# A change to a kernel

A Trainium2 kernel in raw Bass. Each change is traced through the code before it is run; then its result is given, and at the end why.

## The inputs

From the reference program:

~~~python
D_MODEL = 1024
BATCH = 1
SEQ = 256
DEPTH = 4
N_MIXERS = 3
PLE_DIM = 256
D_FF = 2816
EPS = 1e-6
HG_HEADS = 8
HG_DK = D_MODEL // HG_HEADS
HG_DV = D_MODEL // HG_HEADS
HG_CHUNK = 64
ML_HEADS = 4
ML_DQK = D_MODEL // 2 // ML_HEADS
ML_DV = D_MODEL // ML_HEADS
ML_CHUNK = 64
ML_GATE_CAP = 15.0
SW_HEADS = 16
SW_KV_HEADS = 4
SW_GROUP = SW_HEADS // SW_KV_HEADS
SW_HD = 64
WINDOW = 128
SW_BLOCK = 128
N_A = (DEPTH + 2) // 3
N_B = (DEPTH + 1) // 3
N_C = DEPTH // 3
DEPTH_2 = 1
HEAD_DIM = 64
BRANCH_WIDTH = D_MODEL // 2
A_GROUPS = ((128, 1), (512, 4), (2048, 16))
A_HEADS = BRANCH_WIDTH // HEAD_DIM
B_HEADS = BRANCH_WIDTH // HEAD_DIM
B_KV_HEADS = B_HEADS // 4
M_HEADS = 4
M_HEAD_DIM = BRANCH_WIDTH // M_HEADS
N_MEM = 256
GRID_W = 64
ROPE_THETA = 10000.0
Q_BLOCK = 128
NORM_EPS = 1e-6
NEG_INF = -1e30
N_BRANCHES = 3
A_QKV = 3 * len(A_GROUPS) * A_HEADS * HEAD_DIM
B_Q = B_HEADS * HEAD_DIM
B_KV = B_KV_HEADS * HEAD_DIM
M_Q = M_HEADS * M_HEAD_DIM
def setup_inputs(seed=0):
    out = dict(first_inputs(seed))
    for name, value in second_inputs(seed + 1).items():
        if name != "x":
            out[name + "_2"] = value
    return out
def setup_inputs(seed=0):
    import zlib
    import numpy as np
    out = dict(_drawn_inputs(seed))
    spreads = {}
    factors = {'hg_g_norm': 3.362,
     'ml_norm': 6.156,
     'sw_q_norm': 8.0,
     'sw_k_norm': 8.0,
     'sw_sinks': 117.573,
     'b_merge_2': 3.172,
     'q_norm_2': 3.883,
     'k_norm_2': 14.668,
     'g_mem_2': 9.524,
     'w_br_a_2': 3.67,
     'g_post_2': 5.481}
    for name, (base, spread) in spreads.items():
        noise = np.random.default_rng([zlib.crc32(name.encode()), seed]).standard_normal(out[name].shape)
        drawn = base * np.exp(spread * noise) if base else spread * noise
        out[name] = __import__('jax').numpy.asarray(drawn.astype(out[name].dtype))
    for name, factor in factors.items():
        out[name] = (out[name] * factor).astype(out[name].dtype)
    return out
~~~

## The kernel

This version passes the check below. Parts that the changes do not touch are left out, as marked.

~~~python
from contextlib import ExitStack
import numpy as np
import concourse.bass as bass
from concourse import mybir
F32 = mybir.dt.float32
F32R = mybir.dt.float32r
U8 = mybir.dt.uint8
ALU = mybir.AluOpType
ACT = mybir.ActivationFunctionType
AX_X = mybir.AxisListType.X
P = 128
T = 256
TB = T // P
D_MODEL = 1024
# ... lines 15 to 36 left out
UNIT = 2048
RAW = 4
SPLIT = 3
BANKS = 4
# ... lines 41 to 44 left out
KINDS = {
    "ffn": dict(units=HCH + STEPS, banks=HCH, norms=1, resid=KC, hidden=HCH, acc=1),
    "ple": dict(units=5, banks=4, norms=1, resid=KC, ple=1),
    "hg": dict(units=20, banks=20, norms=1, resid=KC, hg=1, wide=2),
    "ml": dict(units=16, banks=16, norms=1, resid=KC, ml=1, wide=2),
    "sw": dict(units=10, banks=10, norms=1, resid=KC, sw=1),
    "second": dict(units=55, banks=49, norms=1, resid=KC, second=1, wide=5),
# ... lines 52 to 282 left out
def build(nc, phases, x_t, p_t, mem_t, weights, smalls_d, post_rows, c_common, c_levels, c_swa, c_second, out):
    begin = starts(phases)
    NU = begin[-1]["units"]
    with ExitStack() as ctx:
# ... lines 287 to 302 left out
        rcol = sb("rcol", [P, 4])
# ... lines 304 to 309 left out
        S = sb("scratch", [P, 18176])
# ... lines 311 to 318 left out
        def chunks(at, n, t=T):
# ... lines 320 to 327 left out
        weights_used = sem("weights_used")
        bank_read = sem("bank_read")
        wide_block = sem("wide_block")
# ... lines 331 to 365 left out
        def at(i, what):
            return begin[i].get(what, 0)
# ... lines 368 to 372 left out
        def bank(e, ring=BANKS):
            return ps[:, e % ring, :]
        def pair_of(e, ring=BANKS):
            return bank(e, ring).rearrange("p (c t) -> p c t", c=2)
# ... lines 377 to 399 left out
        def norm_bank(i):
            return bank(at(i, "banks") + 3) if phases[i][0] == "ple" else ps[:, 7, :]
# ... lines 402 to 411 left out
        FFN_T = [chunks(UNIT + T + 2 * T * i, 2) for i in range(2)]
# ... lines 413 to 417 left out
        HG_V = S[:, 3 * UNIT:4 * UNIT].rearrange("p (b f) -> p b f", b=TB)
# ... lines 419 to 436 left out
        ATT_SW = (ATT_2[0] + [S[:, 0:1024]], ATT_2[1])
# ... lines 438 to 478 left out
        def quad_groups(Q, K, V, pairs, window):
            out = []
            for quad in range(pairs):
                for n in range(TB):
                    k0 = P if window and n == 0 else 0
                    g = dict(slots=4, width=256, k0=k0, scale=HD ** -0.5, scores=[], values=[], quad=quad, n=n)
                    for hh in range(4):
# ... lines 486 to 489 left out
                        g["scores"].append((slot * 256 + k0, T - k0, Q[r, c, n * P:(n + 1) * P], K[r, quad // 2, keys]))
# ... lines 491 to 494 left out
        def memory_groups():
            out = []
            for n in range(TB):
                g = dict(slots=4, width=256, k0=0, scale=P ** -0.5, scores=[], values=[], n=n)
                for h in range(M_HEADS):
                    g["scores"].append((h * 256, 256, SE_QM[:, h, n * P:(n + 1) * P], SE_KM[:, h, :]))
# ... lines 501 to 504 left out
        def dilated_groups(half):
            out = []
            QA, KA, VA = SE_A[half]
            for hp in range(2):
                for n in range(TB):
                    g = dict(slots=2, width=512, k0=0, scale=HD ** -0.5, scores=[], values=[], masked=True, hp=hp, n=n)
                    own_block = slice(n * P, (n + 1) * P)
                    for a, col, keys in ((0, 0, slice(0, T)), (1, 256, own_block), (2, 384, own_block)):
                        for h in range(2):
                            r, c = head_half(h), 2 * a + hp
                            g["scores"].append((512 * h + col, keys.stop - keys.start, QA[r, c, own_block], KA[r, c, keys]))
# ... lines 516 to 530 left out
        ATT = "scores bias exp probs turned pt out taken"
        own = []
        for i, (kind, _) in enumerate(phases):
            names = {"hg": "lbdiff lbexp sig forget qsilu qk blank diag level masked copied o sq sums logs rs gate prod",
                     "ml": "wif gates lin soft row cols ucol bcast arg exp scores w num den guard gexp nrm h sq sums rs done gate prod",
                     "sw": "sq sums rs qk",
                     "second": "xfinal memhi memready memsq memsum memsums memrs memcols sq sums rs x rot swapped roped gate gated mhi mlo merge merged high low post fsq fin frs turned vturn rows"
# ... lines 538 to 571 left out
        def _(pool):
# ... lines 573 to 587 left out
            for i, (kind, layer) in enumerate(phases):
# ... lines 589 to 591 left out
                elif kind == "hg":
                    pool.wait_ge(weights_used, at(i, "units") + 1)
# ... lines 594 to 605 left out
        def _(pe):
# ... lines 607 to 611 left out
            def project(n, e, a, operand_ready=None, by=1, ring=BANKS, besides={}, order=range(KC)):
                pe.wait_ge(weights_split, n + 1)
                pe.wait_ge(bank_read, e + 1 + BANKS - ring)
                for place, k in enumerate(order):
                    if place in besides:
                        besides[place]()
                    if operand_ready:
                        pe.wait_ge(operand_ready[0], operand_ready[1] + place // by + 1)
                    for half in range(2):
                        wc = slice(k * 256 + half * P, k * 256 + (half + 1) * P)
                        for j, (l, r) in enumerate(passes(n % SPLIT, a, k, wc, slice(0, T), True)):
                            last = nc.tensor.matmul(bank(e, ring)[:, half * T:(half + 1) * T], l, r,
                                                    start=(place == 0 and j == 0 and half == 0),
                                                    stop=(place == KC - 1 and j == 2), skip_group_check=True)
                last.then_inc(weights_used, 1)
            def project_tokens(n, e, a, ring=BANKS, besides={}):
                pe.wait_ge(weights_split, n + 1)
                pe.wait_ge(bank_read, e + 1 + BANKS - ring)
                for b in range(TB):
                    for k in range(KC):
                        if k % 2 == 0 and 4 * b + k // 2 in besides:
                            besides[4 * b + k // 2]()
                        wc = slice(k * 256, (k + 1) * 256)
                        for j, (l, r) in enumerate(passes(n % SPLIT, a, k, wc, slice(b * P, (b + 1) * P), False)):
                            last = nc.tensor.matmul(bank(e, ring)[:, b * T:(b + 1) * T], l, r,
                                                    start=(k == 0 and j == 0), stop=(k == KC - 1 and j == 2))
                last.then_inc(weights_used, 1)
            def project_wide(n, e, a, part, ring=BANKS, besides={}, operand_ready=None):
                pe.wait_ge(weights_split, n + 1)
                for b in range(TB):
                    if part == 0:
                        pe.wait_ge(bank_read, e + b + 1 + BANKS - ring)
                    for place in range(4):
                        k = 4 * part + place
                        if 4 * b + place in besides:
                            besides[4 * b + place]()
# ... lines 648 to 650 left out
                        for j, (l, r) in enumerate(passes(n % SPLIT, a, k, wc, slice(b * P, (b + 1) * P), False)):
                            last = nc.tensor.matmul(bank(e + b, ring), l, r, start=(k == 0 and j == 0),
                                                    stop=(k == KC - 1 and j == 2))
                    if part == 1 and b == 0:
                        last.then_inc(wide_block, 1)
                last.then_inc(weights_used, 1)
            def rows(n, a, slot, first, last_unit, cleared=None, finished=None):
# ... lines 658 to 669 left out
                last.then_inc(weights_used, 1)
# ... lines 671 to 691 left out
            def ffn(i):
                n0, e0, h0 = at(i, "units"), at(i, "banks"), at(i, "hidden")
                x0 = KC * i
                def up(j, operand_ready=None, parts=False):
# ... lines 696 to 710 left out
                    last.then_inc(weights_used, 1)
                def up_in_rows(j):
# ... lines 713 to 726 left out
                    last.then_inc(weights_used, 1)
# ... lines 728 to 740 left out
                def first_down():
# ... lines 742 to 749 left out
                    last.then_inc(weights_used, 1)
                def down(d):
# ... lines 752 to 764 left out
                    last.then_inc(weights_used, 1)
# ... lines 766 to 777 left out
            def ple(i):
# ... lines 779 to 782 left out
                project(n0 + 1, e0, XG, (xg_ready, x0), besides={6: lambda: norm_sums(i)}, order=arrival(i))
                project(n0 + 2, e0 + 1, XG)
                project(n0 + 3, e0 + 2, XG)
                pe.wait_ge(rstd_ready, i + 1)
                if phases[i + 1:i + 2] == [("second", 0)]:
                    pe.wait_ge(own[i + 1]["memrs"], 1)
                    project(n0 + 4, e0 + 3, XG)
# ... lines 790 to 793 left out
                for half in range(2):
                    if half:
                        pe.wait_ge(bank_read, e0 + 2 + 5)
                    for k in range(KC):
                        wc = slice(k * 256 + half * P, k * 256 + (half + 1) * P)
                        for j, (l, r) in enumerate(passes(n % SPLIT, XG, k, wc, slice(0, T), True)):
                            last = nc.tensor.matmul(bank(e0 + 3 - half)[:, half * T:(half + 1) * T], l, r,
                                                    start=(k == 0 and j == 0), stop=(k == KC - 1 and j == 2),
                                                    skip_group_check=True)
                    last.then_inc(weights_used if half else ple_half, 1)
            def mixer_head(i):
                n0, e0 = at(i, "units"), at(i, "banks")
                project(n0, e0, XG, (xg_ready, KC * i), order=arrival(i))
                project(n0 + 1, e0 + 1, XG)
                norm_sums(i)
                project(n0 + 2, e0 + 2, XG)
                token_columns(i)
                project(n0 + 3, e0 + 3, XG)
            def w_out(i, n, e):
                for u in range(4):
                    project(n + u, e + u, MO, (mo_ready, 4 * rcols(i)) if u == 0 else None, by=2)
            def w_out_by_halves(i, n, e):
                ready = 4 * rcols(i)
                for part in range(2):
                    for u in range(2):
# ... lines 819 to 821 left out
                        for k in range(4 * part, 4 * part + 4):
                            if u == 0:
                                pe.wait_ge(mo_ready, ready + k // 2 + 1)
                            for half in range(2):
                                wc = slice(k * 256 + half * P, k * 256 + (half + 1) * P)
                                for j, (l, r) in enumerate(passes((n + u) % SPLIT, MO, k, wc, slice(0, T), True)):
                                    last = nc.tensor.matmul(bank(e + u)[:, half * T:(half + 1) * T], l, r,
                                                            start=(k == 0 and j == 0 and half == 0),
                                                            stop=(k == KC - 1 and j == 2), skip_group_check=True)
                        if part == 1:
                            last.then_inc(weights_used, 1)
                for u in range(2, 4):
                    project(n + u, e + u, MO)
            def hg(i):
# ... lines 836 to 838 left out
                for u in range(4, 8):
                    project(n0 + u, e0 + u, XG)
                def diagonal():
                    pe.wait_ge(bank_read, e0 + 8 + 4)
                    pe.wait_ge(m["forget"], 4)
# ... lines 844 to 880 left out
                def outputs():
# ... lines 882 to 884 left out
                    for h in range(HG_HEADS):
                        o = ps[:, 4 + h // 2, (h % 2) * T:(h % 2 + 1) * T]
                        v = HG_V[:, :, h * P:(h + 1) * P]
# ... lines 888 to 903 left out
                project_wide(n0 + 8, e0 + 8, XG, 0, ring=2)
                diagonal()
                level(0)
                project_wide(n0 + 9, e0 + 8, XG, 1, ring=2)
                level(1)
                project_wide(n0 + 10, e0 + 10, XG, 0, ring=2, besides={5: lambda: level(2)})
                project_wide(n0 + 11, e0 + 10, XG, 1, ring=2, besides={2: lambda: level(3)})
                level(4)
                project(n0 + 12, e0 + 12, XG, ring=2, besides={5: lambda: level(5)})
                project(n0 + 13, e0 + 13, XG, ring=2, besides={2: lambda: level(6), 6: across})
                project(n0 + 14, e0 + 14, XG, ring=2,
                        besides={2: outputs, 3: lambda: both_sums(0), 6: lambda: both_sums(2)})
                project(n0 + 15, e0 + 15, XG, ring=2)
                pe.wait_ge(m["logs"], 4)
                w_out_by_halves(i, n0 + 16, e0 + 16)
            def ml(i):
# ... lines 920 to 939 left out
                for h in range(ML_HEADS):
                    nc.tensor.matmul(ps[:, h, 0:T], ML_K[:, h, 0:P], ML_Q[:, h, :], start=True, stop=True)
                    nc.tensor.matmul(ps[:, h, T:T + P], ML_K[:, h, P:T], ML_Q[:, h, P:T],
                                     start=True, stop=True).then_inc(m["scores"], 1)
# ... lines 944 to 972 left out
                for u in range(8, 12):
                    project(n0 + u, e0 + u, XG)
                w_out(i, n0 + 12, e0 + 12)
            def group_steps(g0, groups):
                def scores(g):
                    if g >= len(groups):
                        return
                    pe.wait_ge(att["exp"], g0 + g)
                    if "ready" in groups[g]:
                        pe.wait_ge(*groups[g]["ready"])
                    for col, n, q, k in groups[g]["scores"]:
                        last = nc.tensor.matmul(ps[:, 3 + col // 512, col % 512:col % 512 + n], q, k, start=True, stop=True)
                    last.then_inc(att["scores"], 1)
# ... lines 986 to 1007 left out
                return scores, turn, values
            def attention(g0, groups, bufs):
                PR, PT = bufs
                def scores(g):
                    if g >= len(groups):
                        return
                    G = groups[g]
                    first_bank = 2 * ((g + 1) % 2) if g else 6
                    if g >= 2:
                        pe.wait_ge(att["exp"], g0 + g - 1)
                    for s in range(G["slots"]):
                        head = grouped_head(2 * G["quad"] + s % 2, s // 2)
                        o = ps[:, first_bank + s // 2, s % 2 * 256 + G["k0"]:(s % 2 + 1) * 256]
                        for j, (slope, distance) in enumerate(sw_bias(head, G["k0"])):
                            nc.tensor.matmul(o, slope, distance, start=(s % 2 == 0 and j == 0), stop=False,
                                             skip_group_check=True)
                    if "ready" in G:
                        pe.wait_ge(*G["ready"])
                    for at_, n, q, k in G["scores"]:
                        o = ps[:, first_bank + at_ // 512, at_ % 512:at_ % 512 + n]
                        last = nc.tensor.matmul(o, q, k, start=False, stop=True, skip_group_check=True)
                    last.then_inc(att["scores"], 1)
# ... lines 1030 to 1049 left out
                return scores, turn, values
            def sw(i):
# ... lines 1052 to 1061 left out
                project(n0 + 4, e0 + 4, XG)
# ... lines 1063 to 1065 left out
                scores, turn, values = attention(att_before(i), groups, ATT_SW)
                def first_scores():
                    pe.wait_ge(m["rs"], 4)
                    pe.wait_ge(phase_consts, 16)
                    scores(0)
                    sums(4)
                pe.wait_ge(bank_read, e0 + 4 + 4)
                project_tokens(n0 + 5, e0 + 5, XG, besides={5: first_scores, 6: lambda: scores(1)})
                pe.wait_ge(bank_read, e0 + 6 + 4)
                for g in range(7):
                    scores(g + 2)
# ... lines 1077 to 1080 left out
                def w_out_part(u, chunks_):
# ... lines 1082 to 1085 left out
                    for k in chunks_:
                        if u == 0:
                            pe.wait_ge(mo_ready, 4 * rcols(i) + k // 2 + 1)
                        for half in range(2):
                            wc = slice(k * 256 + half * P, k * 256 + (half + 1) * P)
                            for j, (l, r) in enumerate(passes(n % SPLIT, MO, k, wc, slice(0, T), True)):
                                last = nc.tensor.matmul(bank(e)[:, half * T:(half + 1) * T], l, r,
                                                        start=(k == 0 and j == 0 and half == 0),
                                                        stop=(k == KC - 1 and j == 2), skip_group_check=True)
                    if chunks_[-1] == KC - 1:
                        last.then_inc(weights_used, 1)
# ... lines 1097 to 1104 left out
                for u in range(2, 4):
                    project(n0 + 6 + u, e0 + 8 + u, MO)
# ... lines 1107 to 1109 left out
            def second(i):
                m = own[i]
                n0, e0 = at(i, "units"), at(i, "banks")
                project(n0, e0, MO, (m["memready"], 0))
                project(n0 + 1, e0 + 1, MO)
                norm_sums(i)
                pe.wait_ge(m["memrs"], 1)
                for b in range(TB):
                    last = nc.tensor.matmul(ps[:, 4, T + b:T + b + 1], SE_RMEM[0:1, b * P:(b + 1) * P], ones[0:1, 0:1],
                                            start=True, stop=True)
                last.then_inc(m["memcols"], 1)
                project_wide(n0 + 2, e0 + 2, MO, 0)
                token_columns(i)
                project_wide(n0 + 3, e0 + 2, MO, 1)
                project(n0 + 4, e0 + 4, XG, (xg_ready, KC * i))
                project(n0 + 5, e0 + 5, XG)
                project(n0 + 6, e0 + 6, XG)
                def flat(v):
                    return v.rearrange("p c t -> p (c t)")
                def b_sums():
                    for p in range(3):
                        pe.wait_ge(m["sq"], p + 1)
                        n = SE_B[p].shape[1]
                        nc.tensor.matmul(ps[:, 5 + p, 0:n * T], halves, flat(SE_SQ[:, 2 * p:2 * p + n]),
                                         start=True, stop=True).then_inc(m["sums"], 1)
                    for b in range(TB):
                        last = nc.tensor.transpose(ps[:, 4, b * P:(b + 1) * P], SE_KVB[:, 1, b * P:(b + 1) * P], ident)
                    last.then_inc(m["vturn"], 1)
                def b_rotations():
                    for p in range(3):
# ... lines 1140 to 1146 stand in the diff
                for G in first[2:]:
                    G["ready"] = (m["roped"], 3)
                for half in range(2):
                    u0 = 9 + 9 * half
                    groups = dilated_groups(0) if half else first
                    scores, turn, values = group_steps(att_before(i, 2 * half), groups)
                    if not half:
                        scores(0)
                    first_scores = group_steps(att_before(i, 2 + half), dilated_groups(half))[0]
                    for u in range(9):
                        n, e = n0 + u0 + u, e0 + u0 + u
                        if u < 6:
                            project(n, e, XG, ring=2, besides={2: b_rotations} if u + half == 0 else {})
                        elif u < 8:
                            project_wide(n, e - u % 2, XG, u % 2, ring=2)
                        else:
                            project_tokens(n, e, XG, ring=2)
                        if u == 7:
# ... lines 1165 to 1178 stand in the diff
                    for u in range(4):
                        if br == 0 and u == 1:
                            pe.wait_ge(bank_read, e0 + 33 + 4)
                        project(n + u, e + u, XG)
                    if br == 0:
                        banks_clear(att_before(i, 4))
                    pe.wait_ge(m["mlo"], br + 1)
                    rows(n + 4, MO, 4 * (br % 2), True, False, cleared=(m["merged"], 4 * br - 3, 1) if br else None)
                    rows(n + 5, MO, 4 * (br % 2) + 2, False, True, finished=m["rows"])
                    n, e = n + 6, e + 4
                def turn_x(u):
                    pe.wait_ge(m["merged"], 9 + u)
                    for c in (2 * u, 2 * u + 1):
                        for r in range(RES):
                            cols = slice(r // 2 * T + c % 2 * P, r // 2 * T + (c % 2 + 1) * P)
                            last = nc.tensor.matmul(ps[head_half(r), 4 + u, cols], token_order(x[:, c])[:, r], ident,
                                                    start=True, stop=True)
                    last.then_inc(m["turned"], 1)
                project_wide(n, e, XG, 0, operand_ready=m["low"], besides={1: lambda: turn_x(0), 2: lambda: turn_x(1)})
                project_wide(n + 1, e, XG, 1, operand_ready=m["low"])
                project_wide(n + 2, e + 2, XG, 0)
                project_wide(n + 3, e + 2, XG, 1)
                turn_x(2)
                turn_x(3)
            pe.wait_ge(idle_operand, 1)
            for _ in range(IDLE_STEPS):
# ... lines 1205 to 1209 left out
        def _(act):
            def high(m):
                if m >= NU:
                    return
                act.wait_ge(raw_full[m % RAW], 16 * (m // RAW + 1))
                if m >= SPLIT:
                    act.wait_ge(weights_used, m + 1 - SPLIT)
                nc.scalar.copy(w_hi[:, m % SPLIT, :], raw[:, m % RAW, :]).then_inc(weights_hi, 1)
            def norm(i, early, besides=None):
# ... lines 1219 to 1223 left out
                if i == 0:
                    high(SPLIT - 1)
                high(early)
                if besides and i:
                    besides()
# ... lines 1229 to 1234 left out
                if besides and i == 0:
                    besides()
# ... lines 1237 to 1241 left out
            def ffn(i):
                n0, e0, h0 = at(i, "units"), at(i, "banks"), at(i, "hidden")
                def small(j):
                    act.wait_ge(weights_used, n0 + j + 1)
# ... lines 1246 to 1251 left out
                for j in range(HCH):
                    if 1 < j < HCH - 1:
                        small(j)
                    if j:
                        high(n0 + j + SPLIT)
                    gate = FFN_T[j % 2][:, 0]
                    act.wait_ge(up_scaled, h0 + j + 1)
                    nc.scalar.activation(gate, gate, ACT.Silu).then_inc(silu_ready, 1)
# ... lines 1260 to 1263 left out
                for d in range(STEPS):
                    high(n0 + HCH + d + SPLIT)
# ... lines 1266 to 1271 left out
            def ple(i):
# ... lines 1273 to 1279 left out
                if to_second:
                    nc.scalar.activation(SE_RMEM, SE_RMEM, ACT.Exp, scale=-0.5).then_inc(own[i + 1]["memrs"], 1)
                    for u in range(4):
                        if u < 3:
                            high(n0 + 1 + u + SPLIT)
# ... lines 1285 to 1287 left out
                        if u == 3:
                            high(n0 + 1 + u + SPLIT)
# ... lines 1290 to 1292 left out
                def operand_high(part, *chunks_):
                    act.wait_ge(ple_added, 5 * at(i, "ple") + part + 1)
                    for c in chunks_:
                        nc.scalar.activation(operands(i + 1)[0][0][:, c], x[:, c], ACT.Copy,
                                             scale=gain(next_gain(i + 1), c)).then_inc(x_updated, 1)
                for u in range(3):
                    act.wait_ge(bank_read, e0 + u + 5)
                    sigmoid(PLE_T[:, 2 * u:2 * u + 2])
                    high(n0 + 1 + u + SPLIT)
# ... lines 1302 to 1304 left out
                high(n0 + 4 + SPLIT)
# ... lines 1306 to 1309 left out
            def gates_out(i, m, unit, e, value, func):
                for u in range(4):
                    if u < 3:
                        high(unit + u + SPLIT)
                    act.wait_ge(bank_read, e + u + 5)
                    pair = value[:, 2 * u:2 * u + 2]
                    nc.scalar.activation(pair, pair, func).then_inc(m["gate"], 1)
                    act.wait_ge(m["prod"], u + 1)
                    nc.scalar.copy(mo_hi[:, 2 * u:2 * u + 2], OUT[:, 2 * u:2 * u + 2]).then_inc(mo_high, 1)
                    if u == 3:
                        high(unit + u + SPLIT)
                for u in range(4, 8):
                    high(unit + u + SPLIT)
            def hg(i):
                m = own[i]
                n0, e0 = at(i, "units"), at(i, "banks")
                if phases[i][1] > 0:
                    act.wait_ge(m["lbdiff"], 1)
                    nc.scalar.activation(tiny[:, 16:48], tiny[:, 16:48], ACT.Exp).then_inc(m["lbexp"], 1)
                norm(i, n0 + SPLIT)
                for u in range(4):
                    act.wait_ge(bank_read, e0 + u + 5)
                    k, f = HG_K[:, 2 * u:2 * u + 2], HG_F[:, 2 * u:2 * u + 2]
                    nc.scalar.activation(f, k, ACT.Sigmoid)
                    nc.scalar.activation(k, k, ACT.Sigmoid, scale=-1.0).then_inc(m["sig"], 1)
                    if u:
                        high(n0 + u + SPLIT)
                for u in range(4, 8):
                    high(n0 + u + SPLIT)
# ... lines 1339 to 1346 stand in the diff
                    act.wait_ge(m["level"], 2 * l + 2)
                    A = ps[:, level_bank(l):level_bank(l) + 2, :].rearrange("p b (g t) -> p (b g) t", t=HD)
                    for n in range(P // (2 * w)):
                        s = slice(2 * w * n, 2 * w * n + w)
                        ins = nc.scalar.copy(HG_AT[s, :, s.stop:s.stop + w], A[s, :, n * w:(n + 1) * w])
                    ins.then_inc(m["copied"], 1)
                def gate(u):
                    act.wait_ge(bank_read, e0 + 12 + u + 5)
                    pair = HG_GATE[:, 2 * u:2 * u + 2]
                    nc.scalar.activation(pair, pair, ACT.Silu).then_inc(m["gate"], 1)
                def logs():
                    for p in range(4):
                        act.wait_ge(m["sums"], p + 1)
                        ins = nc.scalar.activation(HG_RS[:, 2 * p:2 * p + 2].rearrange("p c t -> p (c t)"),
                                                   ps[:, 2 + p % 2, :], ACT.Ln, bias=EPSB, scale=1.0 / P)
                        ins.then_inc(m["logs"], 1)
                def root(p):
                    act.wait_ge(m["logs"], p + 1)
                    r = HG_RS[:, 2 * p:2 * p + 2]
                    nc.scalar.activation(r, r, ACT.Exp, scale=-0.5).then_inc(m["rs"], 1)
                def operand(u):
                    act.wait_ge(m["prod"], u + 1)
                    nc.scalar.copy(mo_hi[:, 2 * u:2 * u + 2], OUT[:, 2 * u:2 * u + 2]).then_inc(mo_high, 1)
                copy_rectangles(4)
                copy_rectangles(5)
                gate(0)
                high(n0 + 12 + SPLIT)
# ... lines 1374 to 1378 left out
                gate(1)
                high(n0 + 13 + SPLIT)
# ... lines 1381 to 1387 left out
                high(n0 + 14 + SPLIT)
# ... lines 1389 to 1392 left out
                gate(2)
                gate(3)
                operand(2)
                operand(3)
                high(n0 + 15 + SPLIT)
                for u in range(16, 20):
                    high(n0 + u + SPLIT)
            def ml(i):
# ... lines 1401 to 1403 left out
                for u in range(1, 8):
                    high(n0 + u + SPLIT)
# ... lines 1406 to 1430 left out
            def group_steps(g0, groups):
                def exps(g):
# ... lines 1433 to 1438 left out
                    scores = ps[:, 3:5, :].rearrange("p b t -> p (b t)")
                    for s in range(G["slots"]):
                        part = slice(s * G["width"], (s + 1) * G["width"])
                        p = SE_P[:, part]
                        last = nc.scalar.activation(p, p if "masked" in G else scores[:, part], ACT.Exp, bias=t[:, 4 + s:5 + s],
# ... lines 1444 to 1482 left out
            def sw(i):
# ... lines 1484 to 1504 left out
                for p in range(4):
                    square(p)
                    if p:
                        high(n0 + p + SPLIT)
# ... lines 1509 to 1523 left out
                high(n0 + 4 + SPLIT)
                copies(7)
                operand(3)
                high(n0 + 5 + SPLIT)
                for u in range(4):
                    high(n0 + 6 + u + SPLIT)
            def second(i):
# ... lines 1531 to 1533 left out
                for u in range(1, 4):
                    high(n0 + u + SPLIT)
                for p in range(3):
# ... lines 1537 to 1539 left out
                    high(n0 + 4 + p + SPLIT)
# ... lines 1541 to 1549 left out
                high(n0 + 7 + SPLIT)
                high(n0 + 8 + SPLIT)
                for half in range(2):
# ... lines 1553 to 1555 left out
                    for u in range(9):
                        high(n0 + 9 + 9 * half + u + SPLIT)
# ... lines 1558 to 1562 left out
                def fill(br):
                    if br == 2:
                        act.wait_ge(weights_used, n0 + 39)
# ... lines 1566 to 1568 left out
                for u in range(6):
                    high(n0 + 27 + u + SPLIT)
                    act.wait_ge(bank_read, e0 + 27 + u + 5)
                    t = SE_GATE[u % 2]
                    nc.scalar.activation(t, t, ACT.Silu).then_inc(m["gate"], 1)
# ... lines 1574 to 1579 left out
                for br in range(3):
                    for u in range(4):
                        high(n + u + SPLIT)
# ... lines 1583 to 1589 left out
                    high(n + 4 + SPLIT)
                    if br == 2:
                        for u in range(4):
                            act.wait_ge(m["merged"], 8 + u + 1)
                            nc.scalar.copy(xg_hi[:, 2 * u:2 * u + 2], SE_MERGED[:, 2 * u:2 * u + 2]).then_inc(m["high"], 1)
                    high(n + 5 + SPLIT)
                    n, e = n + 6, e + 4
                nc.scalar.activation(tiny[:, 90:91], EPSB, ACT.Sqrt)
                w = at(i, "wide") + 3
                high(n + SPLIT)
                for p in range(2):
                    for b in range(TB):
                        act.wait_ge(*((weights_used, n + 2 * p + 2) if b else (wide_block, w + p + 1)))
                        nc.scalar.activation(SE_YSQ[:, b, 512 * p:512 * (p + 1)], bank(e + 2 * p + b), ACT.Square,
# ... lines 1604 to 1613 left out
            for i in range(1, SPLIT - 1):
                high(i)
# ... lines 1616 to 1619 left out
        def _(dve):
# ... lines 1621 to 1626 left out
            def low(m):
                if m >= NU:
                    return
                dve.wait_ge(weights_hi, m + 1)
                V.tensor_tensor(w_lo[:, m % SPLIT, :], raw[:, m % RAW, :], w_hi[:, m % SPLIT, :].bitcast(F32),
                                ALU.subtract).then_inc(weights_split, 1)
            def row(v, n):
                return v.unsqueeze(1).broadcast_to([P, n, T])
            def pair(e, fixed=False):
                return (ps[:, e, :] if fixed else bank(e)).rearrange("p (c t) -> p c t", c=2)
# ... lines 1637 to 1640 left out
            def norm(i, early, besides=None):
# ... lines 1642 to 1646 left out
                if besides:
                    besides()
# ... lines 1649 to 1675 left out
            def scale(n, e, dst, ring=BANKS):
                dve.wait_ge(weights_used, n + 1)
                V.tensor_tensor(dst, pair(e % ring, True), row(rstd[:], 2), ALU.mult).then_inc(bank_read, 1)
            def scale_tokens(n, e, dst, col, ring=BANKS):
                dve.wait_ge(weights_used, n + 1)
                for b in range(TB):
                    ins = V.tensor_scalar(dst[:, b], pair(e % ring, True)[:, b], rcol[:, col + b:col + b + 1], None,
                                          ALU.mult)
                ins.then_inc(bank_read, 1)
            def scale_wide(n, e, w, b, dst, col, ring=BANKS):
                dve.wait_ge(*((weights_used, n + 2) if b else (wide_block, w + 1)))
                V.tensor_scalar(dst[:, b], bank(e + b, ring), rcol[:, col + b:col + b + 1], None,
                                ALU.mult).then_inc(bank_read, 1)
            def columns(i):
                dve.wait_ge(rcol_sums, rcols(i) + 1)
                link(V.tensor_copy(rcol[:, 0:2], norm_bank(i)[:, 256:258]))
            def ffn(i):
# ... lines 1693 to 1733 left out
                def fold_small(u):
                    dve.wait_ge(weights_used, n0 + HCH + STEPS - 3 + (u == 0))
# ... lines 1736 to 1742 left out
                for place, u in enumerate(LATE):
                    if u == 0:
                        dve.wait_ge(acc_ready, at(i, "acc") + 1)
                    else:
                        dve.wait_ge(weights_used, n0 + HCH + STEPS - (u != 1))
# ... lines 1748 to 1754 left out
            def ple(i):
# ... lines 1756 to 1801 left out
                dve.wait_ge(weights_used, n0 + 5)
# ... lines 1803 to 1807 left out
            def memory_operand(i, c0, n):
                ready = own[i + 1]
                if c0 == 0:
                    dve.wait_ge(p_loaded, 16 * (at(i, "ple") + 2))
                    dve.wait_ge(weights_used, at(i, "units") + 1)
# ... lines 1813 to 1818 left out
            def tail(i, m, unit, e, gate, value):
# ... lines 1820 to 1823 left out
                for u in range(4):
                    g, v, o = gate[:, 2 * u:2 * u + 2], value[:, 2 * u:2 * u + 2], OUT[:, 2 * u:2 * u + 2]
# ... lines 1826 to 1830 left out
                    dve.wait_ge(m["gate"], u + 1)
# ... lines 1832 to 1835 left out
            def residual(i, unit, e, banks_on=0):
                for u in range(4):
                    dve.wait_ge(weights_used, unit + u + 1)
# ... lines 1839 to 1869 left out
            def hg(i):
# ... lines 1871 to 1874 left out
                for u in range(4):
# ... lines 1876 to 1885 left out
                    ins.then_inc(m["forget"], 1)
# ... lines 1887 to 1897 left out
                def grow(l):
                    w = LEVELS[l]
                    for half in range(2):
                        part = slice(1024 * half, 1024 * (half + 1))
                        t = HG_TOTAL[l][:, 1024 // w * half:1024 // w * (half + 1)].rearrange("p (n a) -> p n a", a=2)
                        q, k = upper(HG_PQ[:, part], w), lower(HG_SUFFIX[:, part], w)
                        n = q.shape[1]
                        dve.wait_ge(m["level"], 2 * l + half + 1)
                        V.tensor_tensor(q, q, t[:, :, 0:1].broadcast_to([P, n, w]), ALU.mult)
                        V.tensor_tensor(k, k, t[:, :, 1:2].broadcast_to([P, n, w]), ALU.mult).then_inc(m["qk"], 1)
                def take_diagonal():
                    dve.wait_ge(m["diag"], 1)
                    dve.wait_ge(m["blank"], 1)
                    for t in range(2):
                        r = slice(t * HD, (t + 1) * HD)
                        A = ps[r, 2:4, :].rearrange("p b (g t) -> p (b g) t", t=HD)
                        ins = V.tensor_tensor(HG_AT[r, :, r], A, ident[r, r].unsqueeze(1).broadcast_to([HD, 16, HD]),
                                              ALU.mult)
                    ins.then_inc(m["masked"], 1)
                def take(l):
                    w = LEVELS[l]
                    dve.wait_ge(m["level"], 2 * l + 2)
                    dve.wait_ge(m["masked"], l + 1)
                    A = ps[:, level_bank(l):level_bank(l) + 2, :].rearrange("p b (g n w) -> p (b g) n w", n=HD // w, w=w)
                    mask = levels[:, l * HD:(l + 1) * HD].rearrange("p (n w) -> p n w", w=w)
                    to = HG_AT.rearrange("p g (n a w) -> p g n a w", a=2, w=w)[:, :, :, 1, :]
                    V.copy_predicated(to, mask.unsqueeze(1).broadcast_to([P, 16, HD // w, w]), A).then_inc(m["masked"], 1)
                def normalise(p):
                    two = slice(2 * p, 2 * p + 2)
                    dve.wait_ge(m["rs"], p + 1)
                    g = S_HGN + phases[i][1] // 3
                    return V.scalar_tensor_tensor(OUT[:, two], pair(4 + p, True), smalls[:, g:g + 1], HG_RS[:, two],
                                                  ALU.mult, ALU.mult)
                def multiply_gate(p):
                    two = slice(2 * p, 2 * p + 2)
                    dve.wait_ge(m["gate"], p + 1)
                    V.tensor_tensor(OUT[:, two], OUT[:, two], HG_GATE[:, two], ALU.mult).then_inc(m["prod"], 1)
                def low_part(u):
# ... lines 1936 to 1944 stand in the diff
                    scale(n0 + u, e0 + u, HG_Q[:, 2 * (u - 4):2 * (u - 4) + 2])
                    low(n0 + u + SPLIT)
                    if u == 4:
                        dve.wait_ge(m["forget"], 4)
                        totals(0)
                    elif u == 5:
                        totals(1)
                        totals(2)
                    elif u == 6:
                        totals(3)
                        totals(4)
                        totals(5)
# ... lines 1957 to 1982 stand in the diff
                low(n0 + 13 + SPLIT)
                gate(2)
                link(normalise(0))
                multiply_gate(0)
                link(normalise(1))
                multiply_gate(1)
                low_part(0)
                low_part(1)
                low(n0 + 14 + SPLIT)
                gate(3)
                normalise(2)
                link(normalise(3))
                multiply_gate(2)
                multiply_gate(3)
                low_part(2)
                low_part(3)
                low(n0 + 15 + SPLIT)
                residual(i, n0 + 16, e0 + 16)
            def ml(i):
                m = own[i]
                n0, e0 = at(i, "units"), at(i, "banks")
                g = next_gain(i)
                V.tensor_tensor(tiny[:, 0:64].rearrange("p (j k g) -> p j k g", j=2, g=4),
                                smalls[:, S_WIF:S_WIF + 64].rearrange("p (k j g) -> p j k g", j=2, g=4),
                                smalls[:, g:g + KC].unsqueeze(1).unsqueeze(3).broadcast_to([P, 2, KC, 4]),
                                ALU.mult).then_inc(m["wif"], 1)
# ... lines 2009 to 2011 left out
                for u in range(8):
# ... lines 2013 to 2017 left out
                    elif u % 2:
                        p = (u - 4) // 2
                        for b in range(TB):
                            scale_wide(n0 + u - 1, e0 + u - 1, at(i, "wide") + p, b, ML_V[:, :, 512 * p:512 * (p + 1)], 0)
# ... lines 2022 to 2046 left out
                for h in range(ML_HEADS):
# ... lines 2048 to 2050 left out
                    dve.wait_ge(m["scores"], h + 1)
# ... lines 2052 to 2071 left out
            def group_steps(g0, groups, place):
                def stats(g):
                    return tiny[:, 32 * (g % 3):32 * (g % 3) + 32]
                def logits(g):
# ... lines 2076 to 2080 left out
                    dve.wait_ge(att["scores"], g0 + g + 1)
# ... lines 2082 to 2088 left out
                    V.tensor_scalar(t[:, 4:4 + n], t[:, 0:n], -G["scale"], None, ALU.mult).then_inc(att["bias"], 1)
# ... lines 2090 to 2100 left out
                def take(g):
                    if not 0 <= g < len(groups):
                        return
                    dve.wait_ge(att["out"], g0 + g + 1)
                    dst, r, n = place(groups[g])
                    V.tensor_copy(dst, ps[r, 7, 0:n * P].rearrange("p (c t) -> p c t", t=P)).then_inc(att["taken"], 1)
                return logits, probs, take
            def attention(g0, groups, bufs, out):
                PR = bufs[0]
                def logits(g):
# ... lines 2111 to 2115 left out
                    dve.wait_ge(att["scores"], g0 + g + 1)
# ... lines 2117 to 2124 left out
                    link(V.scalar_tensor_tensor(mx, sink, 1.0 / G["scale"], mx, ALU.mult, ALU.max))
                    V.scalar_tensor_tensor(sx, sink, 1.0 / G["scale"], mx, ALU.mult, ALU.subtract)
                    V.tensor_scalar(t[:, 4:4 + n], t[:, 0:n], -G["scale"], None, ALU.mult).then_inc(att["bias"], 1)
# ... lines 2128 to 2138 left out
                def take(g):
                    dve.wait_ge(att["out"], g0 + g + 1)
                    dst, r, n = out(groups[g])
                    V.tensor_copy(dst, ps[r, 6 + g % 2, 0:n * P].rearrange("p (c t) -> p c t", t=P)).then_inc(att["taken"], 1)
                return logits, probs, take
# ... lines 2144 to 2147 left out
            def sw(i):
# ... lines 2149 to 2164 left out
                logits, probs, take = attention(
# ... lines 2166 to 2177 left out
                for g in range(1, 5):
                    probs(g)
                    logits(g + 2)
                    take(g - 1)
# ... lines 2182 to 2184 left out
                take(4)
                low_part(0)
                low_part(1)
                take(5)
                probs(7)
                low_part(2)
                take(6)
                low(n0 + 4 + SPLIT)
                take(7)
# ... lines 2194 to 2196 left out
            def second(i):
# ... lines 2198 to 2205 left out
                for u in range(2):
                    dve.wait_ge(weights_used, n0 + u + 1)
# ... lines 2208 to 2211 left out
                link(V.tensor_copy(rcol[:, 2:4], ps[:, 4, T:T + 2]))
                for u in range(2, 4):
                    if u == 3:
                        dve.wait_ge(rstd_ready, i + 1)
                        columns(i)
                        for b in range(TB):
                            scale_wide(n0 + 2, e0 + 2, at(i, "wide"), b, SE_VM, 2)
# ... lines 2219 to 2255 left out
                for half in range(2):
                    u0 = 9 + 9 * half
                    QA, KA, VA = SE_A[half]
                    if half:
                        logits, probs, take = group_steps(att_before(i, 2), dilated_groups(0), place_a(0))
                    else:
                        logits, probs, take = group_steps(att_before(i, 0), memory_and_b(), place)
# ... lines 2263 to 2267 left out
                    for u in range(9):
                        n, e = n0 + u0 + u, e0 + u0 + u
                        if u < 6:
                            scale(n, e, SE_X[u % 2], ring=2)
                        elif u == 7:
                            for b in range(TB):
                                scale_wide(n - 1, e - 1, at(i, "wide") + 1 + half, b, VA[:, :, 0:512], 0, ring=2)
                        elif u == 8:
                            scale_tokens(n, e, VA[:, :, 512:768], 0, ring=2)
# ... lines 2277 to 2279 left out
                        take(u - 1)
# ... lines 2281 to 2297 left out
                logits, probs, take = group_steps(att_before(i, 3), dilated_groups(1), place_a(1))
                for u in range(6):
                    t = SE_GATE[u % 2]
                    c = 4 * BRANCHES[u // 2] + 2 * (u % 2)
                    scale(n0 + 27 + u, e0 + 27 + u, t, ring=2)
                    take(u - 1)
                    low(n0 + 27 + u + SPLIT)
                    logits(u + 1)
                    dve.wait_ge(m["gate"], u + 1)
# ... lines 2307 to 2312 left out
                def merged_low(u):
                    dve.wait_ge(m["high"], u + 1)
                    V.tensor_tensor(xg_lo[:, 2 * u:2 * u + 2], SE_MERGED[:, 2 * u:2 * u + 2],
                                    xg_hi[:, 2 * u:2 * u + 2].bitcast(F32), ALU.subtract).then_inc(m["low"], 1)
                for br in range(3):
# ... lines 2318 to 2326 left out
                    for u in range(4):
                        t, two = SE_GATES[:, 2 * u:2 * u + 2], SE_MERGED[:, 2 * u:2 * u + 2]
                        dve.wait_ge(m["merge"], 4 * br + u + 1)
                        dve.wait_ge(*((m["rows"], 3 * br + u + 1) if u < 3 else (weights_used, n + 6)))
# ... lines 2331 to 2344 left out
                for p in range(2):
                    cols = slice(512 * p, 512 * (p + 1))
                    for b in range(TB):
# ... lines 2348 to 2350 left out
                        V.tensor_tensor(SE_Y[:, b, cols], bank(e + 2 * p + b), SE_POST[:, cols],
# ... lines 2352 to 2363 left out
            V.memset(rcol[:], 0.0).then_inc(bank_read, 4)
# ... lines 2365 to 2384 left out
def kernel(**inputs):
# ... lines 2386 to 2397 left out
    tokens = np.empty((T, D_MODEL), np.float32)
    tokens[residue_order()] = got.transpose(1, 0, 2).reshape(T, D_MODEL)
    return tokens.reshape(1, T, D_MODEL)
~~~

## The check

Each version is built for the chip and then run in the instruction-level simulator with its race detector on. The run must end, and the outputs must be finite and agree with the reference within bounds. A version can fail by a data race, a semaphore race, a deadlock, NaN or inf, wrong values, a read of memory that it has not written, or a refusal by the build. The simulator fills memory that was never written with NaN and refuses most reads of bytes that still belong to an earlier tile.

## Change 1, to the kernel above

~~~diff
--- before.py
+++ after.py
@@ -1140,7 +1140,7 @@
                         pe.wait_ge(m["x"], p + 1)
                         n = SE_B[p].shape[1]
                         nc.tensor.matmul(ps[:, 5 + p, 0:n * T], rot32, flat(SE_B[p]), start=True, stop=True).then_inc(m["rot"], 1)
-                project(n0 + 7, e0 + 7, XG, besides={3: b_sums})
+                project(n0 + 7, e0 + 7, XG, besides={5: b_sums})
                 project(n0 + 8, e0 + 8, XG)
                 pe.wait_ge(bank_read, e0 + 9 + 4)
                 first = memory_and_b()
@@ -1165,14 +1165,14 @@
                             pe.wait_ge(m["roped"], 9 + 6 * half)
                             first_scores(0)
                         values(u - 1)
+                        scores(u + 1)
                         turn(u)
-                        scores(u + 1)
                 scores, turn, values = group_steps(att_before(i, 3), dilated_groups(1))
                 for u in range(6):
                     project(n0 + 27 + u, e0 + 27 + u, XG, ring=2)
                     values(u - 1)
+                    scores(u + 1)
                     turn(u)
-                    scores(u + 1)
                 n, e = n0 + 33, e0 + 33
                 pe.wait_ge(att["bias"], att_before(i, 4))
                 for br in range(3):
@@ -1339,8 +1339,17 @@
                     act.wait_ge(bank_read, e0 + u + 5)
                     q = HG_Q[:, 2 * (u - 4):2 * (u - 4) + 2]
                     nc.scalar.activation(q, q, ACT.Silu).then_inc(m["qsilu"], 1)
-                for u in range(8, 12):
-                    high(n0 + u + SPLIT)
+                def tokens(p, b):
+                    n, e = n0 + 8 + 2 * p, e0 + 8 + 2 * p
+                    act.wait_ge(*((weights_used, n + 2) if b else (wide_block, at(i, "wide") + p + 1)))
+                    nc.scalar.activation(HG_V[:, b, 512 * p:512 * (p + 1)], bank(e + b, 2), ACT.Copy,
+                                         scale=rcol[:, b:b + 1]).then_inc(bank_read, 1)
+                act.wait_ge(m["forget"], 4)
+                for p in range(2):
+                    high(n0 + 8 + 2 * p + SPLIT)
+                    tokens(p, 0)
+                    tokens(p, 1)
+                    high(n0 + 9 + 2 * p + SPLIT)
                 def copy_rectangles(l):
                     w = LEVELS[l]
                     act.wait_ge(m["masked"], 1 + MASKED)
@@ -1936,9 +1945,6 @@
                     dve.wait_ge(mo_high, 4 * rcols(i) + u + 1)
                     V.tensor_tensor(mo_lo[:, 2 * u:2 * u + 2], OUT[:, 2 * u:2 * u + 2],
                                     mo_hi[:, 2 * u:2 * u + 2].bitcast(F32), ALU.subtract).then_inc(mo_ready, 1)
-                def tokens(p, b):
-                    scale_wide(n0 + 8 + 2 * p, e0 + 8 + 2 * p, at(i, "wide") + p, b, HG_V[:, :, 512 * p:512 * (p + 1)], 0,
-                               ring=2)
                 def gate(u):
                     scale(n0 + 12 + u, e0 + 12 + u, HG_GATE[:, 2 * u:2 * u + 2], ring=2)
                 for u in range(4, 8):
@@ -1957,26 +1963,23 @@
                     if u > 4:
                         queries(u - 5)
                 queries(3)
+                take_diagonal()
+                grow(0)
+                take(0)
+                grow(1)
                 low(n0 + 8 + SPLIT)
-                grow(0)
-                take_diagonal()
-                take(0)
-                tokens(0, 0)
-                tokens(0, 1)
+                grow(2)
+                take(1)
+                grow(3)
                 low(n0 + 9 + SPLIT)
-                grow(1)
-                take(1)
-                grow(2)
+                take(2)
+                grow(4)
+                take(3)
                 low(n0 + 10 + SPLIT)
-                take(2)
-                grow(3)
-                take(3)
-                tokens(1, 0)
-                tokens(1, 1)
+                grow(5)
+                dve.wait_ge(bank_read, e0 + 12 + 4)
+                gate(0)
                 low(n0 + 11 + SPLIT)
-                grow(4)
-                grow(5)
-                gate(0)
                 low(n0 + 12 + SPLIT)
                 grow(6)
                 gate(1)
~~~

### Trace

1. The hunks, in diff order.
 - `second`, PE: `besides={3: b_sums}` becomes key 5. It touches PSUM banks 4 to 7, `sq`, `sums`, `vturn`.
 - `second`, PE, both loops: `turn(u); scores(u + 1)` becomes `scores(u + 1); turn(u)`. It touches score banks 3 and 4, `SE_P`, `att["scores"]`, `att["exp"]`.
 - `hg`, ACT: four plain `high` calls become `high` and `tokens` pairs. ACT now reads ring banks 0 and 1, writes `HG_V` and increments `bank_read`.
 - `hg`, DVE: the DVE `tokens` is removed.
 - `hg`, DVE: `take_diagonal`, `grow`, `take` and `low` are reordered, with a new `dve.wait_ge(bank_read, e0 + 12 + 4)` before `gate(0)`.

2. `b_sums` at place 5. It waits for `sq` 1, 2 and 3, then writes banks 5, 6, 7 and 4. `project(n0 + 7, ...)` uses a bank below 4 (ring 4), so no bank is shared with it. The PE queue keeps the same relative order, with two more chunks ahead of the sums, and nothing printed that those chunks need comes from `sums`. Closed.

3. Legality of ACT `tokens`. It is a Copy activation with a `[P,1]` pointer scale, PSUM to SBUF, on [128, 512]. ScalarE may read PSUM, and `operand_high` already scales a Copy by a gain column. The destination `HG_V[:, b, 512p:512(p+1)]` is the same set of elements that `scale_wide` wrote. Legal.

4. Are there two incrementers of `bank_read`, and can a wait be met by the wrong one? DVE's last query scale, u=7, brings the count to e0+8+4 = e0+12. ACT waits `bank_read, e0 + u + 5`, which is e0+12 at u=7, before any token. ACT then adds four, giving e0+13 to e0+16. PE waits e0+13 and e0+14 for `project_wide(n0 + 10)`, and those can only be `tokens(0,0)` and `tokens(0,1)`. `project(n0 + 12)` waits e0+15 and `project(n0 + 13)` waits e0+16. DVE waits e0+16 before `gate(0)` makes e0+17. The increments form one ordered chain, so the new DVE wait closes the semaphore race.

5. Bank reads. `tokens(0,0)` waits `wide_block`, incremented by the last b=0 matmul, and reads the even ring bank while PE writes the odd one. `tokens(0,1)` waits `weights_used` n0+10. The pair for p=1 waits `wide_block` +2 and n0+12. Level results lie outside banks 0 and 1. No conflict. As for `rcol`, ACT has waited for `forget` 4 and for count e0+12. The line calling `columns(i)` in `hg` is left out, but its DVE place ahead of the loop's last scale would be covered.

6. Deadlock in the weight pipeline. DVE has done `low(n0+10)`, so `weights_split` is n0+11 and units n0+8 to n0+10 may run.
 - `grow(1)` needs `level(1)`, after unit n0+9: available.
 - `low(n0+11)` needs `high(n0+11)`, which needs unit n0+8 used: available.
 - `grow(2)` needs `level(2)` at place 5 of unit n0+10, which needs e0+14 from ACT. `tokens(0,1)` needs only unit n0+9.
 - `grow(3)` needs unit n0+11, hence `weights_split` n0+12: given by `low(n0+11)`.
 - `low(n0+12)` precedes `grow(4)`; `level(4)` comes before unit n0+12.
 - `grow(5)` needs `level(5)` inside unit n0+12, with split n0+13 and e0+15: both given.
 - ACT `high(n0+14)` needs n0+12 used: unit n0+11 gives it. `low(n0+15)` needs ACT past both `copy_rectangles` calls and `gate(0)`, whose e0+17 comes from the DVE `gate(0)` ahead of it.
 No cycle in the printed lines.

7. Level banks. With three pairs in banks 2 to 7, `level(l+1)` follows `grow(l)` and would reuse the pair of `level(l-2)`. `take(0)` precedes `grow(2)`, `take(1)` precedes `grow(3)`, `take(2)` precedes `grow(4)` and `take(3)` precedes `grow(5)`. With two pairs and an explicit wait, `level(3)` needs `take(1)`, which also precedes `grow(3)`. The `masked` chain remains 1, 2, 3 and so on. The waits inside `level` are left out, but the order permits either arrangement.

8. Does `HG_V` overlap something DVE still reads? `wide_block` comes after `diagonal()` and `level(0)` on PE, so the query products are complete. `grow(0)` now has no edge to `tokens(0,0)`: previously both stood on DVE, with `grow(0)` first. `grow(0)` reads `HG_TOTAL[0]`, 2048 elements at width 1. Whether that shares `S[:, 3 * UNIT:4 * UNIT]` lies in left-out definitions. This stays a residual risk.

9. `HG_V` readers. `outputs` stands in unit n0+14, after `bank_read` e0+17. All four tokens are counted. Closed.

10. The attention swap and the score banks. `scores(u+1)` waits `att["exp"]` g0+u+1, so the exponentials of group u are complete before banks 3 and 4 are overwritten. In the masked case the logits have also left PSUM. `turn(u)` needs the probabilities of u, which do not need `scores(u+1)`. No deadlock follows.

11. The swap and `SE_P`. ACT uses `p if "masked" in G else scores[:, part]` as input, with `p = SE_P[:, part]`. So for dilated groups DVE puts masked logits into the same unrotated `SE_P` that holds the probabilities that `turn(u)` transposes. What keeps logits(u+1) from overwriting `SE_P` before `turn(u)` reads it? In the old order the PE stream was `turn(u)` then `scores(u+1)`. Matmuls complete in program order, so `dve.wait_ge(att["scores"], g0 + g + 1)` implied that the turn was complete.

12. Now the same count arrives before `turn(u)` is issued. A gate-loop trip at u=1 on DVE: `take(0)` waits for the output of group 0, which proves `turn(0)` only; then `logits(2)` waits for the scores of group 2. On PE the sequence is `values(0)`, `scores(2)`, `turn(1)`. The scores of 2 need only exp of 1, so DVE may write masked logits 2 while `turn(1)` is pending or reading. The `scores` wait alone no longer protects `SE_P`. ACT's exponentials do not help, because the DVE write comes before them. An explicit `turned` wait in the left-out lines of `logits` would close it; none is printed, and the old order made one unnecessary.

13. Weighing. The `hg` rewrite counts out correctly, apart from the unseen scratch overlap. The swap removes the only printed edge from `turn(u)` to the next masked write of `SE_P`. The likeliest first failure is an unordered DVE write against a TensorE read of `SE_P`, with `HG_V` against `grow(0)` behind it. Neither is certain, since the deciding lines are left out.

Verdict before the run: it fails with a data race (chance of passing: 46 in 100).

### Result

The version passed the check.

## Why change 1 passed

A near version failed with a semaphore race:

~~~text
SemaphoreRace: DVE (I-21452) increments semaphore 111:bank_read from 38 to 39 and is not ordered after PE (I-2241)'s wait for it >= 38, which can be met by Activation (I-18139) (incremented it to 38) and also by this update: on hardware the wait may pass after either.
~~~

From that version to this one:

~~~diff
--- before.py
+++ after.py
@@ -1978,4 +1978,5 @@
                 low(n0 + 10 + SPLIT)
                 grow(5)
+                dve.wait_ge(bank_read, e0 + 12 + 4)
                 gate(0)
                 low(n0 + 11 + SPLIT)
~~~

`hg` was most exposed at `bank_read`, a single counter now raised by two engines. ACT's four token copies take it from e0+12 to e0+16, and DVE's `gate(0)` makes e0+17. PE waits for e0+15 before unit n0+12 and for e0+16 before unit n0+13.

`gate(0)` itself waits only for `weights_used` n0+13, the end of unit n0+12. That proves e0+15, reached by `tokens(1, 0)`, but not the increment of `tokens(1, 1)`. Without more, DVE's increment could stand in for ACT's and meet PE's wait for e0+16. `dve.wait_ge(bank_read, e0 + 12 + 4)` puts DVE's increment after ACT's.

The near version lacks exactly that line. Its message names a PE wait for >= 38, Activation's increment to 38 and DVE's from 38 to 39, which matches e0+16 and e0+17 with e0 = 22 (a value inferred, not printed). The rule, that a wait must not be able to be met by different unordered increments, comes from the message.

The added wait makes no cycle. `tokens(1, 1)` needs unit n0+11, whose weights come from `low(n0 + 8 + SPLIT)`, earlier on DVE. `high(n0 + 10 + SPLIT)`, ahead of that copy on ACT, needs unit n0+10 and its own raw weights loaded.

On a chip. No chip run of this version is shown, and a pass in the simulator leaves that open.

The trace in hindsight. The forecast was wrong. Steps 11 and 12 went wrong, over `scores(u + 1)` now standing before `turn(u)`. They correctly saw that the `att["scores"]` count no longer proves that `turn(u)` has read `SE_P`. They then took the old order to be the only protection ("the old order made one unnecessary"), which nothing printed establishes. The loss of one edge shows a place to check, not an unordered pair. Since the race detector passed the version, the accesses it ran were ordered or disjoint; which edge does it is not printed.

Step 8 left `grow(0)` against the ACT write of `HG_V` open in the same way, and the pass reports no race there. Step 13 turned both open points into a forecast of a data race. Step 4 had the real risk: it found the `bank_read` chain and the line that orders it, and its counts of e0+12, e0+13 to e0+16, and e0+17 recount correctly. It did not spell out that `gate(0)` alone proves only e0+15.

To carry over. When part of a shared counter's increments moves to another engine, find for each later increment what its own waits prove about the count. If that falls short of the preceding increment, and the later increment is not ordered after the wait that the preceding one meets either, look for an explicit wait such as `dve.wait_ge(bank_read, e0 + 12 + 4)` and check that it closes no cycle.
